# Convolution and gated-recurrence token mixer followed by a top-4 mixture of experts

A Trainium2 kernel in raw Bass, and a series of changes to it. Each change is traced through the code, then its result is given.

The kernel mixes 256 tokens (with 16 meta tokens in front) through a convolution branch and a recurrent branch, projects the result with `w_out`, routes each token to four of 32 experts and writes a normalised sum. Each expert is a gate-up product into `gub`, a gated activation, a down product, and a `combine` matmul that adds the gated rows to the accumulators. SP streams expert weights into the two-slot rings `gu_ring` and `dn_ring`, even experts in slot 1, odd ones and the extra items in slot 0, and the first uses of `dn_ring` slot 0 are the early-phase views carved from `early`. TensorE does the products, ScalarE and VectorE evacuate PSUM and compute the activations, and gpsimd adds convolution taps and prepares small tables. Hand-written semaphores order everything: `gu_in`, `guh_in`, `dq_in` and `dh_in` count loads in units of 16, while `gu_used`, `dn_used` and `y_ps` tell SP when a slot may be refilled.

## The inputs

The reference program's inputs, by name, type and shape:

~~~text
x: float32 [1, 256, 1024]
meta_tokens: float32 [16, 1024]
g_mix: float32 [1, 1024]
w_in: float32 [1, 1024, 2048]
conv_dw_w: float32 [1, 31, 512]
conv_dw_b: float32 [1, 512]
conv_ln_g: float32 [1, 512]
conv_ln_b: float32 [1, 512]
lru_conv_w: float32 [1, 4, 512]
lru_conv_b: float32 [1, 512]
lru_wa: float32 [1, 8, 64, 64]
lru_ba: float32 [1, 512]
lru_wx: float32 [1, 8, 64, 64]
lru_bx: float32 [1, 512]
lru_lambda: float32 [1, 512]
w_out: float32 [1, 1024, 1024]
g_ffn: float32 [1, 1024]
w_router: float32 [1, 1024, 32]
b_router: float32 [1, 32]
w_gate_up: float32 [1, 32, 1024, 2048]
b_gate_up: float32 [1, 32, 2048]
w_down: float32 [1, 32, 1024, 1024]
b_down: float32 [1, 32, 1024]
g_final: float32 [1024]
~~~

## The kernel

This version passes the check below. Parts that the changes do not touch are left out, as marked.

~~~python
import concourse.bass as bass
from concourse import mybir
from concourse.alu_op_type import AluOpType as ALU
from contextlib import ExitStack
import numpy as np
f32 = mybir.dt.float32
bf16 = mybir.dt.bfloat16
i32 = mybir.dt.int32
ACT = mybir.ActivationFunctionType
AX = mybir.AxisListType
P = 128
D = 1024
KD = D // P
META = 16
SEQ = 256
T = META + SEQ
TT = SEQ // P
CW = 512
CC = CW // P
TAPS = 31
POOL_TAPS = (9, 10, 10, 11)
PROD = 4
LTAPS = 4
NE = 32
TOPK = 4
F2 = 2 * D
SLOTS = 64
EXTRA = SEQ // SLOTS - 1
CAND = EXTRA * NE
XCOLS = 16
ITEMS = NE + XCOLS
LIST = 2
SP_EXP, SP_DONE = 3, 24
NEG_EPS, LN_EPS = 1e-6, 1e-5
V_CW, V_CB, V_LG, V_LB, V_LW, V_LCB, V_BA, V_BX = 0, 31, 32, 33, 34, 38, 39, 40
NV = 41
NG = 2 * KD
GP = 4
PK = KD // GP
C_ID, C_SLOT = 0, P
C_SEL = P + SLOTS
C_IOTA = C_SEL + NE + 1
C_EID = C_IOTA + XCOLS
C_THRC = C_EID + 1
C_COLS = C_THRC + 1
C_TRI = C_COLS
# ... lines 47 to 59 left out
def build(nc, x, meta, g_mix, w_in, cdw, cdb, clg, clb, lcw, lcb, lwa, lba, lwx, lbx, lam,
          w_out, g_ffn, w_router, b_router, w_gu, b_gu, w_dn, b_dn, g_final, const, out):
    ctx = ExitStack()
    with ctx:
        def sb(name, cols, dt=f32):
            return ctx.enter_context(nc.sbuf_tensor(name, [P, cols], dt))
        def sem(name):
            return ctx.enter_context(nc.semaphore(name))
        gu_ring = ctx.enter_context(nc.sbuf_tensor("gu_ring", [P, 2, KD, F2], f32))
        dn_ring = ctx.enter_context(nc.sbuf_tensor("dn_ring", [P, 2, KD, D], f32))
        xh = ctx.enter_context(nc.sbuf_tensor("xh", [P, TT, D], f32))
# ... lines 71 to 85 left out
        early = dn_ring[:, 0, :, :].rearrange("p k n -> p (k n)")
        xg = early[:, 0:KD * T].rearrange("p (k t) -> p k t", k=KD)
        rb = early[:, KD * T:(KD + 1) * T]
        gate0 = early[:, (KD + 1) * T:(KD + 2) * T]
        o = 4 * D
        uT = early[:, o:o + KD * T].rearrange("p (k t) -> p k t", k=KD)
        sq_scr = early[:, o:o + 2 * D]
        o += KD * T
        yc = early[:, o:o + CC * SEQ].rearrange("p (c t) -> p c t", c=CC)
        o += CC * SEQ
        lnr = early[:, o:o + SEQ]
        o += SEQ
        tri = early[:, o:o + P]
        scr = gu_ring[:, 0, 0:CC, :]
        rx = scr[:, :, 0:275]
        rg, lu, ltau, li, lr = (scr[:, :, 276 + T * i:276 + T * (i + 1)] for i in range(5))
        metah = gu_ring[0:META, 1, KD - 1, 0:D]
        vrow = gu_ring[0:NV, 1, KD - 2, 0:CW]
        grow = gu_ring[0:NG, 1, KD - 2, CW:CW + P]
        o = 0
        gpad = reg4[:, o:o + CC * 302].rearrange("p (c t) -> p c t", c=CC)
        o += CC * 302
        sig = reg4[:, o:o + T]
# ... lines 109 to 133 left out
        def small(n):
            nonlocal o
            o += n
            return tabs[:, o - n:o]
# ... lines 138 to 145 left out
        def rsmall(n):
            nonlocal o
            o += n
            return rt[:, o - n:o]
        def two(a, n):
            return a.rearrange("p (t e) -> p t e", t=TT)
# ... lines 152 to 186 left out
        pair = [ctx.enter_context(nc.psum_tensor(f"bank{i}", [P, 1024], f32)) for i in range(2)]
        bank = [pair[i // 2][:, 512 * (i % 2):512 * (i % 2) + 512] for i in range(4)]
        bank += [ctx.enter_context(nc.psum_tensor(f"bank{i}", [P, 512], f32)) for i in range(4, 8)]
# ... lines 190 to 193 left out
        def tap_sum(c, i):
            return bank[4 + c][:, SEQ * i:SEQ * (i + 1)]
        def first_part(i):
            return (db if i % 2 else tb)[:, P * (i // 2):P * (i // 2 + 1)]
        def hacc(d):
            return bank[d % 4][:, SEQ * (d // 4):SEQ * (d // 4 + 1)]
        def col(v, c):
            return colv[:, c * NV + v:c * NV + v + 1]
        def gcol(k):
            return colv[:, CC * NV + k:CC * NV + k + 1]
        id_in, x_in, meta_in = sem("id_in"), [sem("x_in0"), sem("x_in1")], sem("meta_in")
        g_in, lam_in, vec_in, cst_in = sem("g_in"), sem("lam_in"), sem("vec_in"), sem("cst_in")
        tri_ok, selb_ok = sem("tri_ok"), sem("selb_ok")
        lruw_in, route_in, bgu_in = sem("lruw_in"), sem("route_in"), sem("bgu_in")
        win_in = [[sem(f"win_in{p}_{b}") for b in range(2)] for p in range(2 + (KD - 2) // 2)]
        wout_in = [sem(f"wout_in{j}") for j in range(4)]
        gu_in = [[sem(f"gu_in{s}_{j}") for j in range(GP)] for s in range(2)]
        guh_in = [[sem(f"guh_in{s}_{j}") for j in range(2)] for s in range(2)]
        dq_in = [[sem(f"dq_in{s}_{j}") for j in range(4)] for s in range(2)]
        dh_in = [[sem(f"dh_in{s}_{j}") for j in range(2)] for s in range(2)]
        gu_used = [sem("gu_used0"), sem("gu_used1")]
        row_in, row_used = [sem(f"row_in{j}") for j in range(GP)], sem("row_used")
        dn_used = sem("dn_used")
        wout_used = sem("wout_used")
        dv = sem("dve_step")
        bd_zero, wr_ok = sem("bd_zero"), sem("wr_ok")
        set_ok, g_ps, g_ok, vecT, vec_ok = sem("set_ok"), sem("g_ps"), sem("g_ok"), sem("vecT"), sem("vec_ok")
        sq0_ok, ms_ok, rt_ok, dg_ok, rb_ps = sem("sq0_ok"), sem("ms_ok"), sem("rt_ok"), sem("dg_ok"), sem("rb_ps")
        xT_ps, xT_dve, xT_act, uT_ok = sem("xT_ps"), sem("xT_dve"), sem("xT_act"), sem("uT_ok")
        zg_ps, z_ps, zg_act, z_dve, zx_act, zr_act = (sem(n) for n in ("zg_ps", "z_ps", "zg_act", "z_dve", "zx_act", "zr_act"))
# ... lines 224 to 238 left out
        glu_ok, gu_read, sg_ok, act_ok = sem("glu_ok"), sem("gu_read"), sem("sg_ok"), sem("act_ok")
        gT_ps, gT_ok, aT_ps, aT_ok = sem("gT_ps"), sem("gT_ok"), sem("aT_ps"), sem("aT_ok")
        y_ps, y_ok = sem("y_ps"), sem("y_ok")
        tail_in, gfin_in, fin_dve, fin_sq, fin_ev, bd_ps, ms3_ok, rt3_ok, inv3_ok, out_ok, out_act, out_done = (
            sem(n) for n in ("tail_in", "gfin_in", "fin_dve", "fin_sq", "fin_ev", "bd_ps", "ms3_ok", "rt3_ok", "inv3_ok",
                             "out_ok", "out_act", "out_done"))
        w_in_v = w_in[0].rearrange("(k p) (b c n) -> p k b c n", p=P, b=4, c=CC)
        w_out_v = w_out[0].rearrange("(k p) n -> p k n", p=P)
        gu_v = w_gu[0].rearrange("e (p k) n -> e p (k n)", p=P)
        dn_v = w_dn[0].rearrange("e (h p k) n -> e h p (k n)", h=2, p=P)
        def gu_slot(s, j):
            return gu_ring[:, s, PK * j:PK * (j + 1), :].rearrange("p k n -> p (k n)")
        def gu_rows(e, j):
            return gu_v[e, :, PK * F2 * j:PK * F2 * (j + 1)]
        def gu_half(s, j):
            return gu_ring[:, s, 4 * j:4 * j + 4, :].rearrange("p k n -> p (k n)")
        def gu_half_rows(e, j):
            return gu_v[e, :, 4 * F2 * j:4 * F2 * (j + 1)]
        def half_row(a, b):
            return a.rearrange("p (h b n) -> p h b n", h=2, b=2)[:, :, b, :]
        def dn_slot(s, a, b):
            return dn_ring[:, s, a:b, :].rearrange("p k n -> p (k n)")
        def dn_rows(e, a, b):
            return dn_v[e, a // 4, :, D * (a % 4):D * (a % 4 + b - a)]
        def win_at(p):
            if p < 2:
                return gu_ring[:, 0, p, :].rearrange("p (k b n) -> p k b n", k=KD, b=2)
            first = p - p % 2
            both = gu_ring[:, 0, first:first + 2, :].rearrange("p a f -> p (a f)").rearrange("p (k b n) -> p k b n", k=KD, b=2)
            return both[:, :, :, P * (p % 2):P * (p % 2 + 1)]
        def win_sem(p, b):
            return win_in[p if p < 2 else 1 + p // 2][b]
        vec_rows = [(V_CW, 16, cdw[0, 0:16, :]), (V_CW + 16, TAPS - 16, cdw[0, 16:TAPS, :]), (V_CB, 1, cdb), (V_LG, 1, clg), (V_LB, 1, clb), (V_LW, LTAPS, lcw[0]),
# ... lines 272 to 274 left out
        def _(sp):
# ... lines 276 to 278 left out
            def win_single(p):
                piece = win_at(p)
                for b in (1, 0):
                    sp.dma_start(piece[:, :, b, :], w_in_v[:, :, 2 * (p // CC) + b, p % CC, :]).then_inc(win_in[p][b], 16)
            def win_pair(p):
                both = gu_ring[:, 0, p:p + 2, :].rearrange("p a f -> p (a f)").rearrange("p (k b n) -> p k b n", k=KD, b=2)
                for b in (1, 0):
                    src = w_in_v[:, :, 2 * (p // CC) + b, p % CC:p % CC + 2, :].rearrange("p k c n -> p k (c n)")
                    sp.dma_start(both[:, :, b, :], src).then_inc(win_sem(p, b), 16)
            win_single(0)
            for r, n, src in vec_rows:
                sp.dma_start(vrow[r:r + n, :], src).then_inc(vec_in, 16)
            win_single(1)
            for p in range(2, KD, 2):
                win_pair(p)
            def wout_load(j):
                sp.dma_start(dn_ring[:, 1, 2 * j:2 * j + 2, :], w_out_v[:, 2 * j:2 * j + 2, :]).then_inc(wout_in[j], 16)
            def first_load(j):
                sp.dma_start(gu_slot(1, j), gu_rows(0, j)).then_inc(gu_in[1][j], 16)
# ... lines 298 to 304 left out
            first_load(0)
            sp.dma_start(wr, w_router[0].rearrange("(k p) e -> p k e", p=P)).then_inc(route_in, 16)
            sp.dma_start(brow, b_router[0].partition_broadcast(P)).then_inc(route_in, 16)
            sp.dma_start(gffn[:, :], g_ffn[0].rearrange("(p k) -> p k", p=P)).then_inc(route_in, 16)
            first_load(1)
            sp.dma_start(cst[:, P:], const[:, P:C_COLS]).then_inc(cst_in, 16)
            sp.dma_start(tri, const[:, C_TRI:]).then_inc(cst_in, 16)
            wout_load(2)
            first_load(2)
            for b in range(2):
                for h in range(2):
                    r = slice(32 * (2 * b + h), 32 * (2 * b + h) + NE)
                    sp.dma_start(bgu[r, :], b_gu[0, :, 1024 * h + 512 * b:1024 * h + 512 * b + 512]).then_inc(bgu_in, 16)
            wout_load(3)
            sp.wait_ge(xT_ps, KD)
            sp.wait_ge(vecT, 1)
            first_load(3)
            for b in range(2):
                sp.dma_start(tails[64 + 32 * b:96 + 32 * b, :], b_dn[0, :, 512 * b:512 * b + 512]).then_inc(tail_in, 16)
            sp.dma_start(gfin_rows, g_final.rearrange("(b n) -> b n", b=2)).then_inc(gfin_in, 16)
            def gu_quarters(s, e, free):
                for j in range(GP):
                    sp.wait_ge(gu_used[s], free[j])
                    sp.dma_start(gu_slot(s, j), gu_rows(e, j)).then_inc(gu_in[s][j], 16)
            def gu_single_rows(e):
                for j in range(GP):
                    k = PK * j
                    if j == 0:
                        for b in range(2):
                            sp.wait_ge(row_used, b + 1)
                            sp.dma_start(half_row(gu_ring[:, 1, 0, :], b), half_row(gu_v[e, :, 0:F2], b)).then_inc(row_in[0], 16)
                    else:
                        sp.wait_ge(row_used, j + 2)
                        sp.dma_start(gu_ring[:, 1, k, :], gu_v[e, :, F2 * k:F2 * (k + 1)]).then_inc(row_in[j], 16)
                    sp.wait_ge(gu_used[1], j + 1)
                    sp.dma_start(gu_ring[:, 1, k + 1, :], gu_v[e, :, F2 * (k + 1):F2 * (k + 2)]).then_inc(gu_in[1][j], 16)
            def gu_part(s, e, free, j):
                sp.wait_ge(gu_used[s], free + j)
                sp.dma_start(gu_half(s, j), gu_half_rows(e, j)).then_inc(guh_in[s][j], 16)
            def gu_load(s, e, free):
                for j in range(2):
                    gu_part(s, e, free, j)
            def dn_load(s, e, done):
                sp.wait_ge(dn_used, done + 1)
                sp.dma_start(dn_slot(s, 0, 4), dn_rows(e, 0, 4)).then_inc(dh_in[s][0], 16)
                sp.wait_ge(y_ps, done + 1)
                sp.dma_start(dn_slot(s, 4, 8), dn_rows(e, 4, 8)).then_inc(dh_in[s][1], 16)
            def dn_piece(s, e, a, b, done):
                sp.dma_start(dn_slot(s, a, b), dn_rows(e, a, b)).then_inc(done, 16)
            sp.wait_ge(z_dve, 1)
            sp.wait_ge(z_ps, 1)
            dn_piece(0, 1, 0, 4, dq_in[0][0])
            def second_load(j):
                sp.dma_start(gu_slot(0, j), gu_rows(1, j)).then_inc(gu_in[0][j], 16)
            sp.wait_ge(z_ps, CC + 2)
            second_load(2)
            sp.wait_ge(z_ps, KD)
            second_load(3)
            dn_piece(0, 1, 4, 6, dq_in[0][2])
            sp.wait_ge(mixl_ok, 2)
            second_load(0)
            sp.wait_ge(wout_used, 2)
            dn_piece(1, 0, 0, 4, dq_in[1][0])
            sp.wait_ge(tri_ok, 2)
            dn_piece(0, 1, 6, 8, dq_in[0][3])
            sp.wait_ge(mixl_ok, CC)
# ... lines 371 to 376 left out
            for k in range(2):
                sp.wait_ge(row_used, GP + 2 + k)
                dn_piece(1, 2, k, k + 1, dq_in[1][0])
            sp.wait_ge(dn_used, 1)
            dn_piece(1, 2, 2, 4, dq_in[1][1])
            sp.wait_ge(row_used, GP + 4)
            dn_piece(1, 2, 4, 6, dq_in[1][2])
            sp.wait_ge(y_ps, 1)
            dn_piece(1, 2, 6, 8, dq_in[1][3])
            gu_quarters(0, 3, (1, 2, 3, 4))
            dn_load(0, 3, 1)
            gu_quarters(1, 4, (5, 6, 7, 8))
            dn_load(1, 4, 2)
            gu_load(0, 5, 5)
            dn_load(0, 5, 3)
            with sp.Fori(3, NE // 2 - 1) as g:
                gu_load(1, g * 2, g * 2 + 3)
                dn_load(1, g * 2, g * 2 - 2)
                gu_load(0, g * 2 + 1, g * 2 + 1)
                dn_load(0, g * 2 + 1, g * 2 - 1)
            gu_quarters(1, NE - 2, (NE + 1, NE + 1, NE + 2, NE + 2))
            gu_quarters(0, NE - 1, (NE - 1, NE - 1, NE, NE))
            dn_load(1, NE - 2, NE - 4)
            sp.wait_ge(dn_used, NE - 2)
            dn_piece(0, NE - 1, 0, 1, dq_in[0][0])
            dn_piece(0, NE - 1, 1, 2, row_in[1])
            dn_piece(0, NE - 1, 2, 4, dq_in[0][1])
            sp.wait_ge(y_ps, NE - 2)
            dn_piece(0, NE - 1, 4, 6, dq_in[0][2])
            dn_piece(0, NE - 1, 6, 7, dq_in[0][3])
            dn_piece(0, NE - 1, 7, 8, row_in[2])
            sp.wait_ge(q_ok, 1)
            n_x = sp.value_load(qi[0:1, XCOLS:XCOLS + 1], min_val=0, max_val=XCOLS - 1)
            with sp.If(n_x > 0):
                with sp.Fori(0, n_x) as q:
                    e = sp.value_load(qi[0:1, bass.ds(q, 1)], min_val=0, max_val=NE - 1)
                    gu_load(0, e, q * 2 + (NE + 1))
                    dn_load(0, e, q + (NE - 1))
            for i, (t, b) in enumerate(((0, 0), (0, 1), (1, 1))):
                h = slice(512 * b, 512 * b + 512)
                sp.wait_ge(out_ok, i + 1)
                sp.dma_start(out[0, t * P:(t + 1) * P, h], outb[:, t, h]).then_inc(out_done, 16)
            sp.wait_ge(out_done, 32 * TT)
        @block.gpsimd
        def _(pool):
            G = nc.gpsimd
            done = [0]
            def after(ins):
                done[0] += 1
                ins.then_inc(sp_pool, 1)
                pool.wait_ge(sp_pool, done[0])
            pool.wait_ge(lam_in, 16)
            after(G.tensor_scalar(spt[3], lamc, -1.0, 0.0, ALU.mult, ALU.max))
            after(G.tensor_scalar(spt[2], lamc, 0.0, None, ALU.max))
            after(G.tensor_tensor(spt[0], spt[3], spt[2], ALU.add))
            pool.wait_ge(xT_ps, KD)
            pool.wait_ge(dg_ok, 1)
            G.memset(bdiag[:, :, :], 0.0).then_inc(bd_zero, 1)
            n = 0
            for c in range(CC):
                pool.wait_ge(tap_act, 3 * c - 1 if c else 1)
                for i in range(POOL_TAPS[c]):
                    pool.wait_ge(prod_act, n + 1)
                    if i:
                        pool.wait_ge(sum_pool, n)
                    nc.gpsimd.tensor_tensor(yc[:, c, :], yc[:, c, :], prod[:, n % PROD, :], ALU.add).then_inc(sum_pool, 1)
                    n += 1
            pool.wait_ge(sp_act, 2)
            after(G.tensor_tensor(spt[1], spt[1], spt[2], ALU.mult))
            after(G.tensor_tensor(spt[2], spt[1], spt[1], ALU.mult))
# ... lines 447 to 452 left out
            after(G.tensor_tensor(spt[0], spt[0], spt[3], ALU.add))
            after(G.tensor_scalar(sp2, spt[0], 2.0, None, ALU.mult))
            assert done[0] == SP_DONE
            pool.wait_ge(vec_ok, 1)
            for b, half in ((V_BA, hba), (V_BX, hbx)):
                ins = G.tensor_scalar(half, colv[:, 0:CC * NV].rearrange("p (c n) -> p c n", c=CC)[:, :, b], 0.5, None, ALU.mult)
            ins.then_inc(vec_ok, 1)
            pool.wait_ge(route_in, 48)
            pool.wait_ge(g_ok, 1)
            for k in range(KD):
                ins = nc.gpsimd.tensor_scalar(wr[:, k, :], wr[:, k, :], gcol(KD + k), None, ALU.mult)
            ins.then_inc(wr_ok, 1)
            nc.gpsimd.memset(ones_b[:, :], 1.0).then_inc(tri_ok, 1)
            pool.wait_ge(cst_in, 32)
            nc.gpsimd.tensor_copy(tri_b[:, :], tri).then_inc(tri_ok, 1)
        @block.scalar
        def _(act):
            act.dma_start(metah, meta).then_inc(meta_in, 16)
            for r, row in enumerate((g_mix, g_ffn)):
                act.dma_start(grow[KD * r:KD * (r + 1), :], row[0].rearrange("(k n) -> k n", k=KD)).then_inc(g_in, 16)
            act.dma_start(lamc, lam[0].rearrange("(c p) -> p c", p=P), allow_slow_non_contiguous=True).then_inc(lam_in, 16)
            act.wait_ge(set_ok, 1)
            nc.scalar.activation(tiny[:, 38:39], one_col, ACT.Sqrt)
            act.wait_ge(meta_in, 16)
            nc.scalar.activation(early[0:META, 3 * D:4 * D], metah, ACT.Square, accum_out=ssq[0:META, 2:3]).then_inc(sq0_ok, 1)
            act.wait_ge(x_in[1], 16)
            nc.scalar.activation(sq_scr[:, D:2 * D], xh[:, 1, :], ACT.Square, accum_out=ssq[:, 1:2]).then_inc(sq0_ok, 1)
            def scaled_x(k):
                act.wait_ge(xT_ps, k + 1)
                nc.scalar.activation(xg[:, k, :], bank[k][:, 0:T], ACT.Copy, scale=gcol(k)).then_inc(xT_act, 1)
            def raw_x(k):
                nc.scalar.activation(xT[:, k, :], bank[k][:, 0:T], ACT.Copy).then_inc(xT_act, 1)
# ... lines 485 to 504 left out
            def first_tap(c, k, out):
                src = gpad[:, c, META + k:META + k + SEQ]
                if k:
                    nc.scalar.activation(out, src, ACT.Copy, scale=col(V_CW + k, c)).then_inc(tap_act, 1)
                else:
                    nc.scalar.activation(out, src, ACT.Identity, scale=col(V_CW, c), bias=col(V_CB, c)).then_inc(tap_act, 1)
            gate_sigmoid(0)
            n = 0
# ... lines 513 to 527 left out
            def lru_gelu(c):
                act.wait_ge(zg_ps, CC + c + 1)
                nc.scalar.activation(rg[:, c, META:], bank[2 * (c % 2) + 1][:, META:T], ACT.Gelu_apprx_tanh).then_inc(zr_act, 1)
# ... lines 531 to 538 left out
            def lru_copies(c):
                lru_gelu(c)
                lru_rx(c)
# ... lines 542 to 591 left out
            def gather_copy(n):
                act.wait_ge(gath_ps, n)
                nc.scalar.activation(xgn, tb[:, :], ACT.Copy).then_inc(xgc_ok, 1)
            def expert(n):
                act.wait_ge(glu_ok, n + 1)
                nc.scalar.activation(sigm, xglu, ACT.Sigmoid, scale=1.702).then_inc(sg_ok, 1)
                gather_copy(n + 1)
                act.wait_ge(gT_ps, n + 1)
                nc.scalar.activation(gT, gub[1][:, 0:SEQ], ACT.Copy).then_inc(gT_ok, 1)
                act.wait_ge(aT_ps, n + 1)
                nc.scalar.activation(actT, gub[0][:, :], ACT.Copy).then_inc(aT_ok, 1)
                act.wait_ge(y_ps, n + 1)
                nc.scalar.activation(yv, db[:, :], ACT.Copy).then_inc(y_ok, 1)
            expert(0)
            with act.Fori(1, NE - 2) as n:
                expert(n)
            def sigmoid(n, out=sigm):
                act.wait_ge(glu_ok, n + 1)
                nc.scalar.activation(out, xglu, ACT.Sigmoid, scale=1.702).then_inc(sg_ok, 1)
            def gates_copy(n):
                act.wait_ge(gT_ps, n + 1)
                nc.scalar.activation(gT, gub[1][:, 0:SEQ], ACT.Copy).then_inc(gT_ok, 1)
            def act_copy(n):
                act.wait_ge(aT_ps, n + 1)
                nc.scalar.activation(actT, gub[0][:, :], ACT.Copy).then_inc(aT_ok, 1)
            sigmoid(NE - 2)
            gather_copy(NE - 1)
# ... lines 619 to 621 left out
            act.wait_ge(aT_ps, NE)
            nc.scalar.activation(last_actT, gub[0][:, :], ACT.Copy).then_inc(aT_ok, 1)
            act.wait_ge(y_ps, NE - 1)
            nc.scalar.activation(yv, db[:, :], ACT.Copy).then_inc(y_ok, 1)
            gates_copy(NE - 1)
# ... lines 627 to 633 left out
            def square(t):
                nc.scalar.activation(sqb[:, t, :], pair[t][:, :], ACT.Square, accum_out=ssq3[:, t:t + 1]).then_inc(fin_sq, 1)
            def root(t):
                act.wait_ge(fin_sq, t + 1)
                nc.scalar.activation(rstd3[:, t:t + 1], ssq3[:, t:t + 1], ACT.Sqrt, scale=1.0 / D, bias=eps_col).then_inc(rt3_ok, 1)
# ... lines 639 to 650 left out
        def _(v):
            step = [0]
            def link(ins):
                step[0] += 1
                ins.then_inc(dv, 1)
                v.wait_ge(dv, step[0])
            def mark(ins):
                step[0] += 1
                ins.then_inc(dv, 1)
                return step[0]
            V = nc.vector
# ... lines 662 to 674 left out
            def scaled_x(k):
                v.wait_ge(xT_ps, k + 1)
                V.tensor_scalar(xg[:, k, :], bank[k][:, 0:T], gcol(k), None, ALU.mult).then_inc(xT_dve, 1)
            def raw_x(k):
                V.tensor_copy(xT[:, k, :], bank[k][:, 0:T]).then_inc(xT_dve, 1)
# ... lines 680 to 715 left out
            def glu(c):
                v.wait_ge(zg_act, c + 1)
                v.wait_ge(z_ps, c + 1)
                V.tensor_tensor(gpad[:, c, TAPS - 1:TAPS - 1 + T], bank[2 * (c % 2)][:, 0:T], sig, ALU.mult).then_inc(z_dve, 1)
            last = [0, 0]
            def taps(c, first, count):
                for k in range(first, first + count):
                    v.wait_ge(dv, last[k % 2])
# ... lines 724 to 778 left out
            def normal(c):
                v.wait_ge(xc_ok, c + 1)
                V.tensor_tensor(yc[:, c, :], yc[:, c, :], lnr, ALU.mult).then_inc(yn_ok, 1)
# ... lines 782 to 806 left out
            def one_hot(n):
                for t in range(TT):
                    ins = V.tensor_scalar(onehot[:, t, :], slot_no, post[:, t, bass.ds(n, 1)], None, ALU.is_equal)
                ins.then_inc(oh_ok, 1)
# ... lines 811 to 816 left out
            def select(n):
                V.tensor_scalar(selb, ones[:, 0:SLOTS], selt[:, bass.ds(n, 1)], None, ALU.mult).then_inc(selb_ok, 1)
            select(0)
            v.wait_ge(lgp_ps, 4)
# ... lines 821 to 832 left out
            def filled(n, m):
                pos_v = bank[6][:, 0:TT * n].rearrange("p (t e) -> p t e", t=TT)
                return V.scalar_tensor_tensor(post[:, :, 0:n], pos_v, 1.0, m, ALU.add, ALU.mult)
# ... lines 836 to 842 left out
            def chosen():
                link(V.scalar_tensor_tensor(eq, ceq, float(TOPK), eq, ALU.is_le, ALU.mult))
                V.tensor_tensor(mask[:, :, :], gt[:, :, :], eq, ALU.add).then_inc(mask_ok, 1)
                V.tensor_tensor(ex[:, :, :], lg[:, :, :], mx[:, :, 0:1].to_broadcast([P, TT, NE]), ALU.subtract).then_inc(ex_in, 1)
            c9 = slice(0, CAND)
            def gathered(n):
                v.wait_ge(xgT_ps, n + 1)
                V.tensor_tensor(xgT[:, :, :], tb[:, :].rearrange("p (k s) -> p k s", k=KD),
                                gffn[:, :].unsqueeze(2).to_broadcast([P, KD, SLOTS]), ALU.mult).then_inc(xg_ok, 1)
# ... lines 852 to 884 left out
            base = step[0]
            def expert(n, s, freed, between=None, more=True, sigm=sigm):
                if more:
                    one_hot(n + 1)
                for t in range(TT):
                    ins = V.tensor_scalar(wonehot[:, t, :].rearrange("p (h s) -> p h s", h=2), slot_no.unsqueeze(1).to_broadcast([P, 2, SLOTS]), post[:, t, bass.ds(n, 1)], gatet[:, t, bass.ds(n, 1)], ALU.is_equal, ALU.mult)
                ins.then_inc(oh_ok, 1)
                if between:
                    between()
                v.wait_ge(gu_used[s], freed)
                def half(a, b):
                    return a.rearrange("p (k q) -> p k q", k=4)[:, :, 64 * b:64 * b + 64]
                for b in range(2):
                    glu_v = gub[b][:, :].rearrange("p (q k two) -> p two k q", k=4, two=2)
                    ins = V.tensor_scalar(half(xglu, b), glu_v[:, 0], 7.0, None, ALU.min)
                ins.then_inc(glu_ok, 1)
                for b in range(2):
                    glu_v = gub[b][:, :].rearrange("p (q k two) -> p two k q", k=4, two=2)
                    ins = V.tensor_scalar(half(lin, b), glu_v[:, 1], 7.0, -7.0, ALU.min, ALU.max)
                ins.then_inc(gu_read, 1)
                v.wait_ge(gu_read, n + 1)
                v.wait_ge(glu_ok, n + 1)
                V.scalar_tensor_tensor(lin, lin, 1.0, xglu, ALU.add, ALU.mult).then_inc(dv, 1)
                v.wait_ge(dv, n + (base + 1))
                v.wait_ge(sg_ok, n + 1)
                V.tensor_tensor(actv, lin, sigm, ALU.mult).then_inc(act_ok, 1)
                if more:
                    select(n + 1)
                    gathered(n + 1)
            def freed_even(g):
                return g * 2 + 6
            def freed_odd(g):
                return g * 2 + 4
            def two_experts(g, **first):
                expert(g * 2, 1, freed_even(g), **first)
                expert(g * 2 + 1, 0, freed_odd(g))
# ... lines 921 to 949 left out
            expert(NE - 1, 0, freed_odd(NE // 2 - 1), more=False, sigm=last_sigm)
            v.wait_ge(y_ps, NE)
            V.tensor_copy(yv, tb[:, :]).then_inc(y_ok, 1)
            v.wait_ge(q_ok, 1)
# ... lines 954 to 961 left out
            def gained(t, b):
                h = slice(512 * b, 512 * b + 512)
                V.tensor_tensor(outb[:, t, h], accb[t][b][:, :], gfin[b], ALU.mult).then_inc(fin_ev, 1)
            def inverse(t):
                v.wait_ge(rt3_ok, t + 1)
                V.reciprocal(rstd3[:, t:t + 1], rstd3[:, t:t + 1]).then_inc(inv3_ok, 1)
# ... lines 968 to 979 left out
        def _(pe):
            mm = nc.tensor.matmul
            def keep_busy(b, n):
                for _ in range(n):
                    mm(b[:, 0:P], ones[:, :], ones[:, :], start=True, stop=True)
# ... lines 985 to 1049 left out
            def out_proj(k, d):
                m = mixl[:, k - CC, :] if k >= CC else yc[:, k, :]
                return mm(hacc(d), dn_ring[:, 1, k, d * P:(d + 1) * P], m, start=(k == 0 and d < 4), stop=(k == KD - 1), skip_group_check=True)
# ... lines 1053 to 1114 left out
            for t in range(TT):
                ins = mm(lgn[:, t, :], lgT[:, t * P:(t + 1) * P], cst[:, C_SEL:C_SEL + NE + 1], start=(t == 0), stop=True, skip_group_check=True)
            ins.then_inc(lgn_ps, 1)
            turned_back(1, 0)
            turned_back(0, 1)
            turned_back(1, 1)
            def places(n, m):
                mm(bank[6][:, 0:n], tri_b[:, :], m[:, 0, 0:n], start=True, stop=True)
                mm(bank[6][:, n:2 * n], ones_b[:, :], m[:, 0, 0:n], start=False, stop=False, skip_group_check=True)
                mm(bank[6][:, n:2 * n], tri_b[:, :], m[:, 1, 0:n], start=False, stop=True, skip_group_check=True).then_inc(pos_ps, 1)
            def bias(n):
                pe.wait_ge(selb_ok, n + 1)
                for b in range(2):
                    for h in range(2):
                        r = slice(32 * (2 * b + h), 32 * (2 * b + h) + NE)
                        mm(gub[b][64 * h:64 * h + 64, :], selb[r, :], bgu[r, :], start=True, stop=False)
            def gather(n, after):
                pe.wait_ge(oh_ok, after)
                for t in range(TT):
                    for h in range(2):
                        ins = mm(tb[64 * h:64 * h + 64, :], onehot[:, t, :], xn[:, t, 512 * h:512 * h + 512],
                                 start=(t == 0), stop=(t == TT - 1))
                ins.then_inc(gath_ps, 1)
            def turn_gathered(n):
                pe.wait_ge(xgc_ok, n)
                for c in range(4):
                    ins = nc.tensor.transpose(tb[:, c * P:(c + 1) * P], xgn[:, c * P:(c + 1) * P], ident)
                ins.then_inc(xgT_ps, 1)
            def first_gather(i, halves=range(2)):
                for h in halves:
                    for t in range(TT):
# ... lines 1146 to 1148 left out
            def second_part():
                first_gather(1, (1,)).then_inc(first_ps, 1)
            def third_part():
                pe.wait_ge(xn_ok, 8)
                first_gather(2).then_inc(first_ps, 1)
            def fourth_part():
                pe.wait_ge(mask_ok, 2)
                places(NE, mask)
                first_gather(3).then_inc(xgT_ps, 1)
            def counts():
                for b in range(EXTRA):
                    for t in range(TT):
                        ins = mm(db[b * NE:(b + 1) * NE, 0:1], mask[:, t, :], ones_b[:, 0:1], start=(t == 0), stop=(t == TT - 1))
                ins.then_inc(x_pe, 1)
            pe.wait_ge(bgu_in, 64)
            pe.wait_ge(mask_ok, 1)
            pe.wait_ge(tri_ok, 2)
            places(1, mask0)
            bias(0)
            pe.wait_ge(xn_ok, 4)
            pe.wait_ge(oh_ok, 1)
            first_gather(0).then_inc(first_ps, 1)
            first_gather(1, (0,))
            c9 = slice(0, CAND)
            def combine(n, last=False, tiles=range(TT)):
                pe.wait_ge(y_ok, n + 1)
                for t in tiles:
                    for h in range(2):
                        ins = mm(accb[t][h][:, :], gT[64 * h:64 * h + 64, t * P:(t + 1) * P], yv[64 * h:64 * h + 64, :],
                                 start=False, stop=True, skip_group_check=True)
                        if last:
                            ins.then_inc(bd_ps, 1)
            def gate_up(n, s, loads, before, hooks=(), halves=False, freed=4, rows_out=False, rows_in=False):
                if before is not None:
                    pe.wait_ge(gT_ok, n)
                    pe.wait_ge(aT_ok, n)
                    bias(n)
                if before is not None:
                    pe.wait_ge(xg_ok, n + 1)
                for j in range(KD):
                    if before is None and j in (0, 2, 4):
                        pe.wait_ge(first_ok, j // 2 + 1)
                    if before is None and j == 6:
                        pe.wait_ge(xg_ok, 1)
                    if halves and j % 4 == 0:
                        pe.wait_ge(guh_in[s][j // 4], loads * 16)
                    if rows_in and j % PK == 0:
                        pe.wait_ge(row_in[j // PK], 16 if j else 32)
                    if not halves and j % PK == (PK - 1 if rows_in else 0):
                        pe.wait_ge(gu_in[s][j // PK], loads * 16)
                    for b in range(2):
                        for h in range(2):
                            ins = mm(gub[b][64 * h:64 * h + 64, :], xgT[:, j, :],
                                     gu_ring[:, s, j, 1024 * h + 512 * b:1024 * h + 512 * b + 512],
                                     start=False, stop=(j == KD - 1))
                        if rows_out and j == 0 and b == 0:
                            ins.then_inc(row_used, 1)
                    if j % freed == freed - 1:
                        ins.then_inc(gu_used[s], 1)
                    elif rows_out:
                        ins.then_inc(row_used, 1)
                    if j in hooks:
                        hooks[j]()
            def gates_turned(n):
                pe.wait_ge(gu_read, n + 1)
                for t in range(TT):
                    ins = nc.tensor.transpose(gub[1][:, t * P:(t + 1) * P], wonehot[:, t, :], ident)
                ins.then_inc(gT_ps, 1)
            def act_turned(n):
# ... lines 1218 to 1220 left out
                ins.then_inc(aT_ps, 1)
            def down(n, s, loaded, first=False, hooks=(), a=actT, out=db):
                pe.wait_ge(aT_ok, n + 1)
                for k in range(KD):
                    if k in loaded:
                        pe.wait_ge(*loaded[k])
                    at = (k % 4) * P + (k // 4) * SLOTS
                    for h in range(2):
                        ins = mm(out[64 * h:64 * h + 64, :], a[:, at:at + SLOTS], dn_ring[:, s, k, 512 * h:512 * h + 512],
                                 start=(k == 0), stop=(k == KD - 1))
                    if k == 3:
                        ins.then_inc(dn_used, 1)
                    if first and k in (0, 1, 5):
                        ins.then_inc(row_used, 1)
                    if k in hooks:
                        hooks[k]()
                ins.then_inc(y_ps, 1)
            def dn_halves(s, loads):
                return {0: (dh_in[s][0], loads * 16), 4: (dh_in[s][1], loads * 16)}
            def expert_up(n, s, loads, before, hooks=(), before_turn=None, before_down=None, tiles=range(TT), **pieces):
                gate_up(n, s, loads, before, hooks, **pieces)
                if before_turn:
                    before_turn()
                gather(n + 1, n * 2 + 3)
                if before is not None:
                    combine(before, tiles=tiles)
                gates_turned(n)
                act_turned(n)
                turn_gathered(n + 1)
                if before_down:
                    before_down()
            def expert(n, s, loads, before, loaded, down_with=None, **extra):
                expert_up(n, s, loads, before, **extra)
                down(n, s, loaded, **(down_with or {}))
            def list_places():
                pe.wait_ge(x_dve, 1)
                pe.wait_ge(y_ok, LIST * 2)
                mm(db[c9, 1:2], tri_b[c9, 0:CAND], fxb, start=True, stop=True).then_inc(x_pe, 1)
            def wait_list():
                pe.wait_ge(x_dve, 3)
# ... lines 1261 to 1267 left out
            def list_counts():
                pe.wait_ge(x_dve, 2)
                pe.wait_ge(y_ok, LIST * 2 + 1)
                for t in range(TT):
                    nc.tensor.transpose(tb[0:NE, t * P:(t + 1) * P], post[:, t, 0:NE], ident)
# ... lines 1273 to 1279 left out
            def list_tables():
                pe.wait_ge(y_ok, LIST * 2 + 2)
                for t in range(TT):
                    ts = slice(t * XCOLS, (t + 1) * XCOLS)
# ... lines 1284 to 1288 left out
            def wait_tables():
                pe.wait_ge(q_ok, 1)
            def gain_rows():
                pe.wait_ge(gfin_in, 16)
                pe.wait_ge(y_ok, LIST * 2 + 3)
                for b, out in ((0, db), (1, tb)):
                    ins = mm(out[:, :], ident[NE:NE + 2, NE + b:NE + b + 1].to_broadcast([2, P]), gfin_rows, start=True, stop=True)
                ins.then_inc(x_pe, 1)
            def wait_gain():
                pe.wait_ge(x_dve, 4)
            def two_experts(g, first=None, then=None):
                expert(g * 2, 1, g - 2, g * 2 - 1, dn_halves(1, g - 1), halves=True, **(first or {}))
                expert(g * 2 + 1, 0, g - 1, g * 2, dn_halves(0, g), halves=True, **(then or {}))
            def quarters(s, counts):
                return {2 * j: (dq_in[s][j], n * 16) for j, n in enumerate(counts) if n}
            expert(0, 1, 1, None, quarters(1, (1, 0, 1, 1)), freed=PK, rows_out=True, down_with=dict(first=True), hooks={0: second_part, 2: third_part, 4: fourth_part, 6: counts})
            expert(1, 0, 1, 0, quarters(0, (1, 0, 1, 1)), freed=PK)
            expert(2, 1, 2, 1, quarters(1, (3, 1, 2, 2)), freed=PK, rows_in=True)
            expert(3, 0, 2, 2, dn_halves(0, 1))
            mid = KD // 2
            expert(4, 1, 3, 3, dn_halves(1, 1), hooks={mid: list_places})
            expert(5, 0, 1, 4, dn_halves(0, 2), halves=True, hooks={mid: list_counts}, before_turn=wait_list)
            two_experts(LIST + 1, dict(hooks={mid: list_tables}, before_turn=wait_tables),
                        dict(hooks={mid: gain_rows}, before_turn=wait_gain))
            with pe.Fori(LIST + 2, NE // 2 - 1) as g:
                two_experts(g)
            def combine_29():
                combine(NE - 3, tiles=(0,))
            def turn_31():
                act_turned(NE - 1)
            def combine_30():
                combine(NE - 2)
                pe.wait_ge(oh_ok, 2 * NE)
                gates_turned(NE - 1)
            expert_up(NE - 2, 1, 4, NE - 3, hooks={5: combine_29}, tiles=(1,))
            gate_up(NE - 1, 0, 3, NE - 2)
            down(NE - 2, 1, dn_halves(1, NE // 2 - 2), hooks={5: turn_31})
            down(NE - 1, 0, {0: (dq_in[0][0], 32), 1: (row_in[1], 32), 2: (dq_in[0][1], 16), 4: (dq_in[0][2], 32), 6: (dq_in[0][3], 32), 7: (row_in[2], 32)},
                 hooks={1: combine_30}, a=last_actT, out=tb)
            n_x = pe.value_load(qi[0:1, XCOLS:XCOLS + 1], min_val=0, max_val=XCOLS - 1)
            with pe.If(n_x > 0):
                gather(NE, 2 * NE + 1)
                turn_gathered(NE)
                with pe.Fori(0, n_x) as q:
                    expert_up(q + NE, 0, q + (NE // 2 - 2), q + (NE - 1), halves=True)
                    down(q + NE, 0, dn_halves(0, q + (NE // 2 - 1)))
                    pe.wait_ge(y_ok, q + (NE + 1))
            pe.wait_ge(gT_ok, NE)
            combine(NE - 1, last=True)
def kernel(**inputs):
    import numpy as _np
    import concourse.bacc as _bacc
    from concourse import mybir as _mybir
    from concourse.bass_utils import run_bass_kernel_spmd as _run
    nc = _bacc.Bacc("TRN2", target_bir_lowering=False, num_devices=1, dynamic_dma_scratch_size=1024)
    names = ["x", "meta_tokens", "g_mix", "w_in", "conv_dw_w", "conv_dw_b", "conv_ln_g", "conv_ln_b",
             "lru_conv_w", "lru_conv_b", "lru_wa", "lru_ba", "lru_wx", "lru_bx", "lru_lambda", "w_out",
             "g_ffn", "w_router", "b_router", "w_gate_up", "b_gate_up", "w_down", "b_down", "g_final"]
    arrays, args = {}, []
    for name in names + ["shape_constants"]:
        a = constants() if name == "shape_constants" else _np.ascontiguousarray(inputs[name])
        arrays[f"in_{name}"] = a
        args.append(nc.dram_tensor(f"in_{name}", a.shape, _mybir.dt.from_np(a.dtype), kind="ExternalInput").ap())
    out = nc.dram_tensor("out_0", (1, SEQ, D), _mybir.dt.float32, kind="ExternalOutput").ap()
# ... lines 1353 to 1356 left out
~~~

## The check

Each version is built for the chip and then run in the instruction-level simulator with its race detector on. The run must end, and the outputs must be finite and agree with the reference within bounds. A version can fail by a data race (a PSUM bank conflict among them), a semaphore race, a deadlock, NaN or inf, wrong values, a read of memory that it has not written, or a refusal by the build. The simulator fills memory that was never written with NaN and refuses most reads of bytes that still belong to an earlier tile.

## Change 1, to the kernel above

This one passes the check and is taken as given; a later change starts from it.

~~~diff
--- before.py
+++ after.py
@@ -96,6 +96,8 @@
         lnr = early[:, o:o + SEQ]
         o += SEQ
         tri = early[:, o:o + P]
+        o += P
+        bgu_rows = early[:, o:o + 512]
         scr = gu_ring[:, 0, 0:CC, :]
         rx = scr[:, :, 0:275]
         rg, lu, ltau, li, lr = (scr[:, :, 276 + T * i:276 + T * (i + 1)] for i in range(5))
@@ -211,6 +213,7 @@
         guh_in = [[sem(f"guh_in{s}_{j}") for j in range(2)] for s in range(2)]
         dq_in = [[sem(f"dq_in{s}_{j}") for j in range(4)] for s in range(2)]
         dh_in = [[sem(f"dh_in{s}_{j}") for j in range(2)] for s in range(2)]
+        dw_in = [sem("dw_in0"), sem("dw_in1")]
         gu_used = [sem("gu_used0"), sem("gu_used1")]
         row_in, row_used = [sem(f"row_in{j}") for j in range(GP)], sem("row_used")
         dn_used = sem("dn_used")
~~~

## Change 2, to the kernel above

~~~diff
--- before.py
+++ after.py
@@ -211,6 +211,7 @@
         guh_in = [[sem(f"guh_in{s}_{j}") for j in range(2)] for s in range(2)]
         dq_in = [[sem(f"dq_in{s}_{j}") for j in range(4)] for s in range(2)]
         dh_in = [[sem(f"dh_in{s}_{j}") for j in range(2)] for s in range(2)]
+        dw_in = [sem("dw_in0"), sem("dw_in1")]
         gu_used = [sem("gu_used0"), sem("gu_used1")]
         row_in, row_used = [sem(f"row_in{j}") for j in range(GP)], sem("row_used")
         dn_used = sem("dn_used")
@@ -245,7 +246,7 @@
         w_in_v = w_in[0].rearrange("(k p) (b c n) -> p k b c n", p=P, b=4, c=CC)
         w_out_v = w_out[0].rearrange("(k p) n -> p k n", p=P)
         gu_v = w_gu[0].rearrange("e (p k) n -> e p (k n)", p=P)
-        dn_v = w_dn[0].rearrange("e (h p k) n -> e h p (k n)", h=2, p=P)
+        dn_v = w_dn[0].rearrange("e (p k) n -> e p (k n)", p=P)
         def gu_slot(s, j):
             return gu_ring[:, s, PK * j:PK * (j + 1), :].rearrange("p k n -> p (k n)")
         def gu_rows(e, j):
@@ -255,11 +256,13 @@
         def gu_half_rows(e, j):
             return gu_v[e, :, 4 * F2 * j:4 * F2 * (j + 1)]
         def half_row(a, b):
-            return a.rearrange("p (h b n) -> p h b n", h=2, b=2)[:, :, b, :]
+            return a[:, 1024 * b:1024 * b + 1024]
+        def of_half(a, h):
+            return a.rearrange("p (q h r) -> p h q r", h=2, r=8)[:, h, :, :]
         def dn_slot(s, a, b):
             return dn_ring[:, s, a:b, :].rearrange("p k n -> p (k n)")
         def dn_rows(e, a, b):
-            return dn_v[e, a // 4, :, D * (a % 4):D * (a % 4 + b - a)]
+            return dn_v[e, :, D * a:D * b]
         def win_at(p):
             if p < 2:
                 return gu_ring[:, 0, p, :].rearrange("p (k b n) -> p k b n", k=KD, b=2)
@@ -311,10 +314,8 @@
             sp.dma_start(tri, const[:, C_TRI:]).then_inc(cst_in, 16)
             wout_load(2)
             first_load(2)
-            for b in range(2):
-                for h in range(2):
-                    r = slice(32 * (2 * b + h), 32 * (2 * b + h) + NE)
-                    sp.dma_start(bgu[r, :], b_gu[0, :, 1024 * h + 512 * b:1024 * h + 512 * b + 512]).then_inc(bgu_in, 16)
+            for i in range(4):
+                sp.dma_start(bgu[32 * i:32 * i + NE, :], b_gu[0, :, 512 * i:512 * i + 512]).then_inc(bgu_in, 16)
             wout_load(3)
             sp.wait_ge(xT_ps, KD)
             sp.wait_ge(vecT, 1)
@@ -349,6 +350,9 @@
                 sp.dma_start(dn_slot(s, 0, 4), dn_rows(e, 0, 4)).then_inc(dh_in[s][0], 16)
                 sp.wait_ge(y_ps, done + 1)
                 sp.dma_start(dn_slot(s, 4, 8), dn_rows(e, 4, 8)).then_inc(dh_in[s][1], 16)
+            def dn_whole(s, e, done):
+                sp.wait_ge(y_ps, done + 1)
+                sp.dma_start(dn_slot(s, 0, KD), dn_rows(e, 0, KD)).then_inc(dw_in[s], 16)
             def dn_piece(s, e, a, b, done):
                 sp.dma_start(dn_slot(s, a, b), dn_rows(e, a, b)).then_inc(done, 16)
             sp.wait_ge(z_dve, 1)
@@ -391,9 +395,9 @@
             dn_load(0, 5, 3)
             with sp.Fori(3, NE // 2 - 1) as g:
                 gu_load(1, g * 2, g * 2 + 3)
-                dn_load(1, g * 2, g * 2 - 2)
+                dn_whole(1, g * 2, g * 2 - 2)
                 gu_load(0, g * 2 + 1, g * 2 + 1)
-                dn_load(0, g * 2 + 1, g * 2 - 1)
+                dn_whole(0, g * 2 + 1, g * 2 - 1)
             gu_quarters(1, NE - 2, (NE + 1, NE + 1, NE + 2, NE + 2))
             gu_quarters(0, NE - 1, (NE - 1, NE - 1, NE, NE))
             dn_load(1, NE - 2, NE - 4)
@@ -1125,9 +1129,11 @@
             def bias(n):
                 pe.wait_ge(selb_ok, n + 1)
                 for b in range(2):
-                    for h in range(2):
-                        r = slice(32 * (2 * b + h), 32 * (2 * b + h) + NE)
-                        mm(gub[b][64 * h:64 * h + 64, :], selb[r, :], bgu[r, :], start=True, stop=False)
+                    for i in range(2):
+                        r = slice(32 * (2 * b + i), 32 * (2 * b + i) + NE)
+                        for h in range(2):
+                            mm(gub[b][64 * h:64 * h + 64, 256 * i:256 * i + 256], selb[r, :], of_half(bgu[r, :], h),
+                               start=(i == 0), stop=False, skip_group_check=True)
             def gather(n, after):
                 pe.wait_ge(oh_ok, after)
                 for t in range(TT):
@@ -1199,7 +1205,7 @@
                     for b in range(2):
                         for h in range(2):
                             ins = mm(gub[b][64 * h:64 * h + 64, :], xgT[:, j, :],
-                                     gu_ring[:, s, j, 1024 * h + 512 * b:1024 * h + 512 * b + 512],
+                                     of_half(gu_ring[:, s, j, 1024 * b:1024 * b + 1024], h),
                                      start=False, stop=(j == KD - 1))
                         if rows_out and j == 0 and b == 0:
                             ins.then_inc(row_used, 1)
@@ -1297,8 +1303,8 @@
             def wait_gain():
                 pe.wait_ge(x_dve, 4)
             def two_experts(g, first=None, then=None):
-                expert(g * 2, 1, g - 2, g * 2 - 1, dn_halves(1, g - 1), halves=True, **(first or {}))
-                expert(g * 2 + 1, 0, g - 1, g * 2, dn_halves(0, g), halves=True, **(then or {}))
+                expert(g * 2, 1, g - 2, g * 2 - 1, {0: (dw_in[1], (g - 2) * 16)}, halves=True, **(first or {}))
+                expert(g * 2 + 1, 0, g - 1, g * 2, {0: (dw_in[0], (g - 2) * 16)}, halves=True, **(then or {}))
             def quarters(s, counts):
                 return {2 * j: (dq_in[s][j], n * 16) for j, n in enumerate(counts) if n}
             expert(0, 1, 1, None, quarters(1, (1, 0, 1, 1)), freed=PK, rows_out=True, down_with=dict(first=True), hooks={0: second_part, 2: third_part, 4: fourth_part, 6: counts})
@@ -1322,7 +1328,7 @@
                 gates_turned(NE - 1)
             expert_up(NE - 2, 1, 4, NE - 3, hooks={5: combine_29}, tiles=(1,))
             gate_up(NE - 1, 0, 3, NE - 2)
-            down(NE - 2, 1, dn_halves(1, NE // 2 - 2), hooks={5: turn_31})
+            down(NE - 2, 1, dn_halves(1, 2), hooks={5: turn_31})
             down(NE - 1, 0, {0: (dq_in[0][0], 32), 1: (row_in[1], 32), 2: (dq_in[0][1], 16), 4: (dq_in[0][2], 32), 6: (dq_in[0][3], 32), 7: (row_in[2], 32)},
                  hooks={1: combine_30}, a=last_actT, out=tb)
             n_x = pe.value_load(qi[0:1, XCOLS:XCOLS + 1], min_val=0, max_val=XCOLS - 1)
@@ -1331,7 +1337,7 @@
                 turn_gathered(NE)
                 with pe.Fori(0, n_x) as q:
                     expert_up(q + NE, 0, q + (NE // 2 - 2), q + (NE - 1), halves=True)
-                    down(q + NE, 0, dn_halves(0, q + (NE // 2 - 1)))
+                    down(q + NE, 0, dn_halves(0, q + 3))
                     pe.wait_ge(y_ok, q + (NE + 1))
             pe.wait_ge(gT_ok, NE)
             combine(NE - 1, last=True)
~~~

The change interleaves the gate-up halves through `of_half`, regroups `w_dn` rows, splits each bias matmul in two, and loads the looped experts' down weights whole under `dw_in`. Two things are to be checked: whether the `start=(i == 0)` matmuls of `bias` leave each `gub` column holding its bias exactly once, and whether each `dw_in` and `dh_in` wait counts the load it guards.

For each `b`, `bias` now issues four matmuls into `gub[b]`, whose 512 fp32 columns fill one 2 KiB bank. The `i == 0` pair writes columns 0–255 with `start` set, which clears the bank's written-bits; the `i == 1` pair then finds columns 256–511 clear and overwrites them. Executed one after another, they would leave each bias once.

They are not held one after another. For `b == 0` the operands `selb[r, :]` and `bgu[r, :]` start at partition 0 for `i == 0` and at 32 for `i == 1`: two row tiles. With `h == 0` both write partitions 0–63 of the same bank, and no semaphore wait stands between them. The Trainium skill's page "PSUM — Partial Sum Buffer" leaves ordering row tiles within a bank to software and gives error 1004 from four columns up; here there are 256.

The load counts do hold: `dw_in` gains 16 per trip from `g` = 3 against `(g - 2) * 16`, and `dh_in[1]` serves experts 4 and 30 as counts 1 and 2. The first `bias(0)` collides.

Verdict: it fails with a data race.

Result: the version failed with a data race.

~~~text
PsumBankConflict: PSUM bank conflict (core 0): PE WRITE(bank4) and the earlier PE WRITE(bank4) both use PSUM bank 4, partitions 0-31, and nothing orders them: the earlier instruction is PE instruction #281 and engine PE is only synchronized with PE instructions through #265. PSUM collision: two Tensor Engine matmuls from different row tiles (stationary operands at SBUF partitions 0 and 32, tiling mode 32x64) write the same PSUM bank quadrant (partitions 0-63 and 0-63) without ordering. The PE array runs different row tiles of one tiling mode concurrently; on trn2 this is NRT error 1004 (PSUM_COLLISION) at 4 or more fp32 columns per matmul and silently wrong sums at 1-2 columns. Order the two with a semaphore wait, or put them on different banks. (neuron-cc's scheduler fences such pairs, in a pass concourse does not run; Tile serializes the accesses to each PSUM bank.)
[cut]
~~~

## Change 3, on top of change 1

~~~diff
--- before.py
+++ after.py
@@ -248,7 +248,7 @@
         w_in_v = w_in[0].rearrange("(k p) (b c n) -> p k b c n", p=P, b=4, c=CC)
         w_out_v = w_out[0].rearrange("(k p) n -> p k n", p=P)
         gu_v = w_gu[0].rearrange("e (p k) n -> e p (k n)", p=P)
-        dn_v = w_dn[0].rearrange("e (h p k) n -> e h p (k n)", h=2, p=P)
+        dn_v = w_dn[0].rearrange("e (p k) n -> e p (k n)", p=P)
         def gu_slot(s, j):
             return gu_ring[:, s, PK * j:PK * (j + 1), :].rearrange("p k n -> p (k n)")
         def gu_rows(e, j):
@@ -258,11 +258,13 @@
         def gu_half_rows(e, j):
             return gu_v[e, :, 4 * F2 * j:4 * F2 * (j + 1)]
         def half_row(a, b):
-            return a.rearrange("p (h b n) -> p h b n", h=2, b=2)[:, :, b, :]
+            return a[:, 1024 * b:1024 * b + 1024]
+        def of_half(a, h):
+            return a.rearrange("p (q h r) -> p h q r", h=2, r=8)[:, h, :, :]
         def dn_slot(s, a, b):
             return dn_ring[:, s, a:b, :].rearrange("p k n -> p (k n)")
         def dn_rows(e, a, b):
-            return dn_v[e, a // 4, :, D * (a % 4):D * (a % 4 + b - a)]
+            return dn_v[e, :, D * a:D * b]
         def win_at(p):
             if p < 2:
                 return gu_ring[:, 0, p, :].rearrange("p (k b n) -> p k b n", k=KD, b=2)
@@ -314,10 +316,8 @@
             sp.dma_start(tri, const[:, C_TRI:]).then_inc(cst_in, 16)
             wout_load(2)
             first_load(2)
-            for b in range(2):
-                for h in range(2):
-                    r = slice(32 * (2 * b + h), 32 * (2 * b + h) + NE)
-                    sp.dma_start(bgu[r, :], b_gu[0, :, 1024 * h + 512 * b:1024 * h + 512 * b + 512]).then_inc(bgu_in, 16)
+            for i in range(4):
+                sp.dma_start(bgu_rows[32 * i:32 * i + NE, :], b_gu[0, :, 512 * i:512 * i + 512]).then_inc(bgu_in, 16)
             wout_load(3)
             sp.wait_ge(xT_ps, KD)
             sp.wait_ge(vecT, 1)
@@ -352,6 +352,9 @@
                 sp.dma_start(dn_slot(s, 0, 4), dn_rows(e, 0, 4)).then_inc(dh_in[s][0], 16)
                 sp.wait_ge(y_ps, done + 1)
                 sp.dma_start(dn_slot(s, 4, 8), dn_rows(e, 4, 8)).then_inc(dh_in[s][1], 16)
+            def dn_whole(s, e, done):
+                sp.wait_ge(y_ps, done + 1)
+                sp.dma_start(dn_slot(s, 0, KD), dn_rows(e, 0, KD)).then_inc(dw_in[s], 16)
             def dn_piece(s, e, a, b, done):
                 sp.dma_start(dn_slot(s, a, b), dn_rows(e, a, b)).then_inc(done, 16)
             sp.wait_ge(z_dve, 1)
@@ -394,9 +397,9 @@
             dn_load(0, 5, 3)
             with sp.Fori(3, NE // 2 - 1) as g:
                 gu_load(1, g * 2, g * 2 + 3)
-                dn_load(1, g * 2, g * 2 - 2)
+                dn_whole(1, g * 2, g * 2 - 2)
                 gu_load(0, g * 2 + 1, g * 2 + 1)
-                dn_load(0, g * 2 + 1, g * 2 - 1)
+                dn_whole(0, g * 2 + 1, g * 2 - 1)
             gu_quarters(1, NE - 2, (NE + 1, NE + 1, NE + 2, NE + 2))
             gu_quarters(0, NE - 1, (NE - 1, NE - 1, NE, NE))
             dn_load(1, NE - 2, NE - 4)
@@ -466,6 +469,14 @@
                 ins = nc.gpsimd.tensor_scalar(wr[:, k, :], wr[:, k, :], gcol(KD + k), None, ALU.mult)
             ins.then_inc(wr_ok, 1)
             nc.gpsimd.memset(ones_b[:, :], 1.0).then_inc(tri_ok, 1)
+            pool.wait_ge(bgu_in, 64)
+            pool.wait_ge(tri_ok, 1)
+            for b in range(2):
+                for i in range(2):
+                    src = bgu_rows[32 * (2 * b + i):32 * (2 * b + i) + NE, :]
+                    for h in range(2):
+                        r = slice(32 * (2 * b + h), 32 * (2 * b + h) + NE)
+                        after(G.tensor_copy(bgu[r, 256 * i:256 * i + 256].rearrange("p (q r) -> p q r", r=8), of_half(src, h)))
             pool.wait_ge(cst_in, 32)
             nc.gpsimd.tensor_copy(tri_b[:, :], tri).then_inc(tri_ok, 1)
         @block.scalar
@@ -1202,7 +1213,7 @@
                     for b in range(2):
                         for h in range(2):
                             ins = mm(gub[b][64 * h:64 * h + 64, :], xgT[:, j, :],
-                                     gu_ring[:, s, j, 1024 * h + 512 * b:1024 * h + 512 * b + 512],
+                                     of_half(gu_ring[:, s, j, 1024 * b:1024 * b + 1024], h),
                                      start=False, stop=(j == KD - 1))
                         if rows_out and j == 0 and b == 0:
                             ins.then_inc(row_used, 1)
@@ -1300,8 +1311,8 @@
             def wait_gain():
                 pe.wait_ge(x_dve, 4)
             def two_experts(g, first=None, then=None):
-                expert(g * 2, 1, g - 2, g * 2 - 1, dn_halves(1, g - 1), halves=True, **(first or {}))
-                expert(g * 2 + 1, 0, g - 1, g * 2, dn_halves(0, g), halves=True, **(then or {}))
+                expert(g * 2, 1, g - 2, g * 2 - 1, {0: (dw_in[1], (g - 2) * 16)}, halves=True, **(first or {}))
+                expert(g * 2 + 1, 0, g - 1, g * 2, {0: (dw_in[0], (g - 2) * 16)}, halves=True, **(then or {}))
             def quarters(s, counts):
                 return {2 * j: (dq_in[s][j], n * 16) for j, n in enumerate(counts) if n}
             expert(0, 1, 1, None, quarters(1, (1, 0, 1, 1)), freed=PK, rows_out=True, down_with=dict(first=True), hooks={0: second_part, 2: third_part, 4: fourth_part, 6: counts})
@@ -1325,7 +1336,7 @@
                 gates_turned(NE - 1)
             expert_up(NE - 2, 1, 4, NE - 3, hooks={5: combine_29}, tiles=(1,))
             gate_up(NE - 1, 0, 3, NE - 2)
-            down(NE - 2, 1, dn_halves(1, NE // 2 - 2), hooks={5: turn_31})
+            down(NE - 2, 1, dn_halves(1, 2), hooks={5: turn_31})
             down(NE - 1, 0, {0: (dq_in[0][0], 32), 1: (row_in[1], 32), 2: (dq_in[0][1], 16), 4: (dq_in[0][2], 32), 6: (dq_in[0][3], 32), 7: (row_in[2], 32)},
                  hooks={1: combine_30}, a=last_actT, out=tb)
             n_x = pe.value_load(qi[0:1, XCOLS:XCOLS + 1], min_val=0, max_val=XCOLS - 1)
@@ -1334,7 +1345,7 @@
                 turn_gathered(NE)
                 with pe.Fori(0, n_x) as q:
                     expert_up(q + NE, 0, q + (NE // 2 - 2), q + (NE - 1), halves=True)
-                    down(q + NE, 0, dn_halves(0, q + (NE // 2 - 1)))
+                    down(q + NE, 0, dn_halves(0, q + 3))
                     pe.wait_ge(y_ok, q + (NE + 1))
             pe.wait_ge(gT_ok, NE)
             combine(NE - 1, last=True)
~~~

The change interleaves the gate-up halves through `of_half`, rearranges biases from `bgu_rows` into `bgu` on gpsimd, and loads the looped experts' down weights whole under `dw_in`. Two things are to be checked: whether each `dw_in` and `dh_in` wait counts the load it guards, and whether `bgu_rows` stays intact until copied and `bgu` is complete before `bias(0)`.

SP's loop runs `g` from 3 to 14, and each trip adds 16 to `dw_in[1]` and `dw_in[0]`. The tensor engine takes `two_experts(LIST + 1)`, which is `g` = 3, then 4 to 14, so pair `g` is load `g - 2`, the count it waits for. That leaves `dh_in[1]` with experts 4 and 30, awaited as 1 and 2, and `dh_in[0]` with experts 3, 5 and the extra items, awaited as 1, 2 and `q + 3`. Every count names its own load.

`bgu_rows` occupies columns 4096 + 2176 + 1024 + 256 + 128 = 7680 to 8191 of slot 0. The next writer there is `dn_piece(0, 1, 6, 8, dq_in[0][3])`, behind `sp.wait_ge(tri_ok, 2)`. Gpsimd waits for `bgu_in` 64, sends eight copies through `after`, which waits out each one, and only then issues the `tri_b` copy that brings `tri_ok` to 2. The source therefore survives until it is copied.

The tensor engine waits for the same 2 before `bias(0)`. Each 32-partition group of `bgu` has by then received 256 columns twice, in the `of_half` order of the weights.

Verdict: it passes the check.

Result: the version passed the check.

## Change 4, on top of change 3

~~~diff
--- before.py
+++ after.py
@@ -470,7 +470,6 @@
             ins.then_inc(wr_ok, 1)
             nc.gpsimd.memset(ones_b[:, :], 1.0).then_inc(tri_ok, 1)
             pool.wait_ge(bgu_in, 64)
-            pool.wait_ge(tri_ok, 1)
             for b in range(2):
                 for i in range(2):
                     src = bgu_rows[32 * (2 * b + i):32 * (2 * b + i) + NE, :]
@@ -1174,7 +1173,6 @@
                     for t in range(TT):
                         ins = mm(db[b * NE:(b + 1) * NE, 0:1], mask[:, t, :], ones_b[:, 0:1], start=(t == 0), stop=(t == TT - 1))
                 ins.then_inc(x_pe, 1)
-            pe.wait_ge(bgu_in, 64)
             pe.wait_ge(mask_ok, 1)
             pe.wait_ge(tri_ok, 2)
             places(1, mask0)
~~~

The change deletes gpsimd's wait for `tri_ok` ahead of the copies into `bgu`, and the tensor engine's wait for `bgu_in` ahead of `places(1, mask0)`. Two things are to be checked: whether `tri_ok` reaching 2 implies that every copy into `bgu` has finished before `bias(0)`, and whether the gpsimd copies need nothing that the `ones_b` memset orders.

Gpsimd raises `tri_ok` twice: at the `ones_b` memset and at the copy into `tri_b`. Between them stand `pool.wait_ge(bgu_in, 64)` and eight copies passed to `after`, which waits for `sp_pool` to reach 25, then 26, up to 32. The `tri_b` copy is issued only once the eighth has completed. `bias(0)` reads `bgu`, which those copies write, and it stands behind `pe.wait_ge(tri_ok, 2)`, so a count of 2 covers both the loads and the copies.

The memset writes `ones_b`; the copies read `bgu_rows` and write `bgu`, so no bytes are shared. Partitions are shared, though: the second copy reads partitions 0–31 and writes 32–63, where cores 2 and 3 ran the memset.

The first copy goes from partitions 0–31 to 0–31, staying with the cores that own them. By the Trainium skill's page "GPSIMD Engine Reference", a core takes the next instruction after finishing its share of the last, and an instruction completes only when all eight cores signal, idle ones included. The first `after` wait therefore already places every core past the memset.

Verdict: it passes the check.

Result: the version passed the check.

## Change 5, on top of change 3

~~~diff
--- before.py
+++ after.py
@@ -395,14 +395,23 @@
             dn_load(1, 4, 2)
             gu_load(0, 5, 5)
             dn_load(0, 5, 3)
-            with sp.Fori(3, NE // 2 - 1) as g:
+            with sp.Fori(3, NE // 2 - 2) as g:
                 gu_load(1, g * 2, g * 2 + 3)
                 dn_whole(1, g * 2, g * 2 - 2)
                 gu_load(0, g * 2 + 1, g * 2 + 1)
                 dn_whole(0, g * 2 + 1, g * 2 - 1)
+            gu_quarters(1, NE - 4, (NE - 1, NE - 1, NE, NE))
+            dn_load(1, NE - 4, NE - 6)
+            gu_quarters(0, NE - 3, (NE - 3, NE - 3, NE - 2, NE - 2))
+            dn_load(0, NE - 3, NE - 5)
             gu_quarters(1, NE - 2, (NE + 1, NE + 1, NE + 2, NE + 2))
             gu_quarters(0, NE - 1, (NE - 1, NE - 1, NE, NE))
-            dn_load(1, NE - 2, NE - 4)
+            sp.wait_ge(dn_used, NE - 3)
+            dn_piece(1, NE - 2, 0, 2, dq_in[1][0])
+            dn_piece(1, NE - 2, 2, 4, dq_in[1][1])
+            sp.wait_ge(y_ps, NE - 3)
+            dn_piece(1, NE - 2, 4, 6, dq_in[1][2])
+            dn_piece(1, NE - 2, 6, 8, dq_in[1][3])
             sp.wait_ge(dn_used, NE - 2)
             dn_piece(0, NE - 1, 0, 1, dq_in[0][0])
             dn_piece(0, NE - 1, 1, 2, row_in[1])
@@ -469,14 +478,6 @@
                 ins = nc.gpsimd.tensor_scalar(wr[:, k, :], wr[:, k, :], gcol(KD + k), None, ALU.mult)
             ins.then_inc(wr_ok, 1)
             nc.gpsimd.memset(ones_b[:, :], 1.0).then_inc(tri_ok, 1)
-            pool.wait_ge(bgu_in, 64)
-            pool.wait_ge(tri_ok, 1)
-            for b in range(2):
-                for i in range(2):
-                    src = bgu_rows[32 * (2 * b + i):32 * (2 * b + i) + NE, :]
-                    for h in range(2):
-                        r = slice(32 * (2 * b + h), 32 * (2 * b + h) + NE)
-                        after(G.tensor_copy(bgu[r, 256 * i:256 * i + 256].rearrange("p (q r) -> p q r", r=8), of_half(src, h)))
             pool.wait_ge(cst_in, 32)
             nc.gpsimd.tensor_copy(tri_b[:, :], tri).then_inc(tri_ok, 1)
         @block.scalar
@@ -1324,8 +1325,10 @@
             expert(5, 0, 1, 4, dn_halves(0, 2), halves=True, hooks={mid: list_counts}, before_turn=wait_list)
             two_experts(LIST + 1, dict(hooks={mid: list_tables}, before_turn=wait_tables),
                         dict(hooks={mid: gain_rows}, before_turn=wait_gain))
-            with pe.Fori(LIST + 2, NE // 2 - 1) as g:
+            with pe.Fori(LIST + 2, NE // 2 - 2) as g:
                 two_experts(g)
+            expert(NE - 4, 1, 4, NE - 5, dn_halves(1, 2))
+            expert(NE - 3, 0, 3, NE - 4, dn_halves(0, 3))
             def combine_29():
                 combine(NE - 3, tiles=(0,))
             def turn_31():
@@ -1334,9 +1337,9 @@
                 combine(NE - 2)
                 pe.wait_ge(oh_ok, 2 * NE)
                 gates_turned(NE - 1)
-            expert_up(NE - 2, 1, 4, NE - 3, hooks={5: combine_29}, tiles=(1,))
-            gate_up(NE - 1, 0, 3, NE - 2)
-            down(NE - 2, 1, dn_halves(1, 2), hooks={5: turn_31})
+            expert_up(NE - 2, 1, 5, NE - 3, hooks={5: combine_29}, tiles=(1,))
+            gate_up(NE - 1, 0, 4, NE - 2)
+            down(NE - 2, 1, quarters(1, (4, 2, 3, 3)), hooks={5: turn_31})
             down(NE - 1, 0, {0: (dq_in[0][0], 32), 1: (row_in[1], 32), 2: (dq_in[0][1], 16), 4: (dq_in[0][2], 32), 6: (dq_in[0][3], 32), 7: (row_in[2], 32)},
                  hooks={1: combine_30}, a=last_actT, out=tb)
             n_x = pe.value_load(qi[0:1, XCOLS:XCOLS + 1], min_val=0, max_val=XCOLS - 1)
@@ -1344,8 +1347,8 @@
                 gather(NE, 2 * NE + 1)
                 turn_gathered(NE)
                 with pe.Fori(0, n_x) as q:
-                    expert_up(q + NE, 0, q + (NE // 2 - 2), q + (NE - 1), halves=True)
-                    down(q + NE, 0, dn_halves(0, q + 3))
+                    expert_up(q + NE, 0, q + (NE // 2 - 3), q + (NE - 1), halves=True)
+                    down(q + NE, 0, dn_halves(0, q + 4))
                     pe.wait_ge(y_ok, q + (NE + 1))
             pe.wait_ge(gT_ok, NE)
             combine(NE - 1, last=True)
~~~

The change takes the last looped expert pair out of the loops, loads expert `NE - 2`'s down weights in four pieces, and removes gpsimd's copies from `bgu_rows` into `bgu`. Two things are to be checked: whether the tail's `gu_in`, `guh_in`, `dh_in` and `dq_in` counts match the loads issued, and whether `bgu` holds the biases when `bias(0)` reads it.

The tail's loops now end at `g` = 13. `gu_in[1]` then counts loads 4 and 5 for experts 28 and 30, and `gu_in[0]` loads 3 and 4 for experts 29 and 31, as awaited. `dh_in` reaches 2 and 3, and `dq_in[1]` reaches (4, 2, 3, 3), matching `quarters(1, (4, 2, 3, 3))`. The extra items wait for `q + 13` and `q + 4`. The counts agree.

`bgu_rows` is columns 7680–8191 of `dn_ring` slot 0, and `dn_piece(0, 1, 6, 8, dq_in[0][3])` overwrites columns 6144–8191. Its guard is `sp.wait_ge(tri_ok, 2)`. With `pool.wait_ge(bgu_in, 64)` gone, `tri_ok` reaches 2 from the memset and a copy that waits for `cst_in`, not `bgu_in`. Sharing SP's queue does not help: the loads put two partitions on each of 16 engines, the piece eight, and the Trainium skill's page "DMA: Bandwidth & Descriptors" orders nothing across engines.

A second fault follows: nothing fills `bgu`, which `bias(0)` reads. That read also stands behind `mask_ok`, the routing choice, which the piece does not need, so the two unordered writes are met first.

Verdict: it fails with a data race.

Result: the version failed with a data race.

~~~text
RaceCondition: Single-core race (core 0)
WRITE(dn_ring) without proper synchronization with prior op WRITE(dn_ring) that updates bgu_in to 16, but this WRITE only waited on bgu_in >= 0. Both are SDMA packets (numbered per (queue, engine) ring, over the whole run, in the order their producers registered them): prior is packets on HWDGE queue of SP (qSPDynamicHW) engines 0,1,2,3,4,5,6,7,8,9,10,11,12,13,14,15 (#37 on engine 0); current is packets on HWDGE queue of SP (qSPDynamicHW) engines 0,1,2,3,4,5,6,7,8,9,10,11,12,13,14,15 (#52 on engine 0): the two DMAs spray these bytes over their engines differently (or the simulator does not kno [cut]
[cut]
~~~
